# A change to a kernel

A Trainium2 kernel in raw Bass. Each change is traced through the code before it is run; then its result is given, and at the end why.

## The inputs

From the reference program:

~~~python
D_MODEL = 1024
BATCH = 1
SEQ = 1024
DEPTH = 1
CHUNK = 64
Q_BLOCK = 128
NORM_EPS = 1e-6
GDN_HEADS = 4
GDN_HEAD_DIM = 128
GDN_WIDTH = GDN_HEADS * GDN_HEAD_DIM
CONV_WIDTH = 4
MLA_HEADS = 8
MLA_NOPE_DIM = 64
MLA_ROPE_DIM = 32
MLA_V_DIM = 64
MLA_Q_RANK = 256
MLA_KV_RANK = 128
MLA_WIDTH = MLA_HEADS * MLA_V_DIM
ROPE_THETA = 10000.0
MIX_WIDTH = GDN_WIDTH + MLA_WIDTH
D_FF = 4 * D_MODEL
IN_SIZES = (GDN_WIDTH, GDN_WIDTH, GDN_WIDTH, GDN_WIDTH, GDN_HEADS, GDN_HEADS,
            MLA_Q_RANK, MLA_KV_RANK, MLA_ROPE_DIM)
IN_WIDTH = 4 * GDN_WIDTH + 2 * GDN_HEADS + MLA_Q_RANK + MLA_KV_RANK + MLA_ROPE_DIM
CONV_WIDTH_2 = 512
CONV_GROUPS = 8
CONV_TAPS = 3
N_HEADS = 8
HEAD_DIM = 64
ATTN_WIDTH = N_HEADS * HEAD_DIM
D_FF_2 = 4 * D_MODEL
N_MOD = 6
EPS = 1e-6
IN_COLS = 3 * CONV_WIDTH_2 + 3 * ATTN_WIDTH + 2 * D_MODEL
_drawn_inputs = setup_inputs
def setup_inputs(seed=0):
    out = dict(first_inputs(seed))
    for name, value in second_inputs(seed + 1).items():
        if name != "x":
            out[name + "_2"] = value
    return out
def setup_inputs(seed=0):
    import zlib
    import numpy as np
    out = dict(_drawn_inputs(seed))
    spreads = {}
    factors = {'q_norm': 3.555,
     'b_ada_2': 5.437,
     'g_post_mix_2': 4.236,
     'g_pre_mlp_2': 4.196,
     'g_post_mlp_2': 4.137}
    for name, (base, spread) in spreads.items():
        noise = np.random.default_rng([zlib.crc32(name.encode()), seed]).standard_normal(out[name].shape)
        drawn = base * np.exp(spread * noise) if base else spread * noise
        out[name] = __import__('jax').numpy.asarray(drawn.astype(out[name].dtype))
    for name, factor in factors.items():
        out[name] = (out[name] * factor).astype(out[name].dtype)
    return out
~~~

## The kernel

This version passes the check below. Parts that the changes do not touch are left out, as marked.

~~~python
import math
from contextlib import ExitStack
import concourse.bass as bass
import numpy as np
from concourse import mybir
F32 = mybir.dt.float32
F32R = mybir.dt.float32r
I32 = mybir.dt.int32
ALU = mybir.AluOpType
ACT = mybir.ActivationFunctionType
AX_X = mybir.AxisListType.X
P = 128
# ... lines 13 to 19 left out
GDN_HEADS = 4
CHUNK = 64
# ... lines 22 to 42 left out
SB_DIM = 64
# ... lines 44 to 125 left out
SB_ORDERS = ((3, 4, 2, 5, 1, 6, 0, 7),) * 3 + ((3, 4, 2, 7, 1, 6, 0, 5),)
# ... lines 127 to 188 left out
def sb_runs(i, half):
    tiles = sorted(SB_ORDERS[i][4 * half:4 * half + 4])
    cuts = [n for n in range(4) if n == 0 or tiles[n] != tiles[n - 1] + 1] + [4]
    return [(tiles[a] * P, a * P, (b - a) * P) for a, b in zip(cuts, cuts[1:])]
# ... lines 193 to 195 left out
GDN_PAIRS = NT // 2
GDN_BLOCKS = 2 * GDN_HEADS // 2
# ... lines 198 to 200 left out
def gdn_half(g):
    return slice(g * CHUNK, (g + 1) * CHUNK)
# ... lines 203 to 205 left out
MLA_BANKS = (1, 3, 1, 3, 7, 7)
MLA_FIRST_BANKS = (7, 0, 1, 2, 3, 6)
# ... lines 208 to 222 left out
TWO_PI_MID = math.floor((TWO_PI - 6.28125) * 2 ** 21) / 2 ** 21
TWO_PI_PARTS = (6.28125, TWO_PI_MID, TWO_PI - 6.28125 - TWO_PI_MID)
ROUND = 1.5 * 2.0 ** 23
PI_BELOW = 3.1415925
# ... lines 227 to 234 stand in the diff
C_QUARTER = C_SIGN + 1
C_QUARTER_ANGLE = C_QUARTER + 1
N_CONST = C_QUARTER_ANGLE + 1
V_MIXPRE, V_FFNPRE, V_QN, V_KVN, V_CONV = 0, 8, 16, 18, 19
# ... lines 239 to 244 left out
def constants():
    c = np.zeros((P, N_CONST), np.float32)
    r, k = np.arange(P)[:, None], np.arange(P)[None, :]
    same = r // CHUNK == k // CHUNK
    c[:, C_ID:C_ID + P] = r == k
    c[:, C_ONES:C_ONES + P] = 1.0
    c[:, C_CSUM:C_CSUM + P] = same & (r <= k)
# ... lines 252 to 258 stand in the diff
    j = np.arange(ROPE // 2)
    freq = (ROPE_THETA ** (-2.0 * j / ROPE)).astype(np.float32)
    c[:, C_FREQ] = np.tile(freq, 8)
    c[0:2 * ROPE, C_SIGN] = 1.0
# ... lines 263 to 266 left out
class Ring:
    SLOTS = 4
    def __init__(self, sem, total, raws, his, los, after=None):
# ... lines 270 to 294 left out
    def split(self, pool, n0, trips, j, width=1024):
# ... lines 296 to 302 left out
        pool.tensor_tensor(self.lo[s][:, 0:width], self.raw[r][:, 0:width], self.hi[s][:, 0:width].bitcast(F32),
                           ALU.subtract).then_inc(self.split_done, 1)
    def split_high(self, act, j):
        r, s = j % self.nraw, j % self.nslab
        act.wait_ge(self.raw_full[r], self.fills[r] * 16 + 16 * (j // self.nraw) + 16)
        act.copy(self.hi[s][:], self.raw[r][:]).then_inc(self.hi_done, 1)
    def split_low(self, dve, j):
        r, s = j % self.nraw, j % self.nslab
        dve.wait_ge(self.hi_done, self.base + j + 1)
        dve.tensor_tensor(self.lo[s][:], self.raw[r][:], self.hi[s][:].bitcast(F32), ALU.subtract).then_inc(self.split_done, 1)
# ... lines 313 to 329 left out
def two_blocks(nc, d, out):
    ctx = ExitStack()
    with ctx:
        sems = {}
        def sem(name):
            first = LATER[name][0] if name in LATER else name
            if first not in sems:
                sems[first] = ctx.enter_context(nc.semaphore(first))
            return sems[first]
        SB0 = 16512
        def sb(name, kb, shape, dt=F32):
            t = nc.alloc_sbuf_tensor_at(name, list(shape), dt, offset=SB0 + int(kb * 1024))
            return t
        consts = sb("consts", 0, [P, N_CONST])
# ... lines 344 to 385 left out
        q_f = [[sb(f"q_feat{x}{h}", kb, [P, SEQ]) for h, kb in enumerate(kbs)] for x, kbs in enumerate(((57, 29), (185, 189)))]
        k_f = [[sb(f"k_feat{x}{h}", kb, [P, SEQ]) for h, kb in enumerate(kbs)] for x, kbs in enumerate(((61, 33), (193, 45)))]
        probs = [sb(f"probs{i}", kb, [P, SEQ]) for i, kb in enumerate((9, 13, 17, 25))]
        probs_t = [sb(f"probs_t{i}", kb, [P, HALF]) for i, kb in enumerate((41, 43, 199.25, 201.25))]
# ... lines 390 to 409 left out
        g_blk = sb("g_by_block", 198, [P, 6, NT, GDN_BLOCKS])
        G_CUM, G_KEY, G_EPS, G_EG, G_CD, G_CV = range(6)
# ... lines 412 to 414 left out
        ea_b = sb("exp_a_log", 207.4375, [P, GDN_HEADS])
        def head_tile(name, kb):
            return sb(name, kb, [P, GDN_HEADS, P])
        def tile_pair(name, kb):
# ... lines 419 to 438 stand in the diff
        o_rstd = sb("o_rstd", 189.0625, [P, GDN_BLOCKS])
        up_raw = [sb(f"up_raw{s}", kb, [P, KD, 2 * P]) for s, kb in enumerate((9, 65))]
        up_hi = [sb(f"up_hi{s}", 25 + 4 * s, [P, 4, P], F32R) for s in range(UP_SLOTS)]
# ... lines 442 to 444 left out
        up_part = [{p: sb(f"up_part{s}_{p}", kb + 2 * n, [P, HALF]) for n, p in enumerate((1, 6, 7))} for s, kb in enumerate((193, 199))]
        up_hid = [sb(f"up_hid{s}", kb, [P, 2, SEQ]) for s, kb in enumerate((81, 185))]
        ada_part = [sb(f"ada_part{i}", kb, [P, P]) for i, kb in enumerate((3, 3.5, 8.25, 207))]
        up_temp = sb("up_temp", 89, [P, KD, SEQ])
        act_lo_f = sb("act_lo_f32", 89, [P, KD, SEQ])
        t_ops = {kind: sb(f"t_ops_{kind}", kb, [P, 2, 4, 4, 256], F32R) for kind, kb in (("t23", 153), ("t4", 57))}
        t_sums = {kind: sb(f"t_sums_{kind}", kb, [P, 2, 4, 4, 256]) for kind, kb in (("t23", 153), ("t4", 57))}
        t_vals = [[sb(f"t_vals{h}{n}", kb, [P, 4, HALF]) for n, kb in enumerate(kbs)] for h, kbs in enumerate(((199, 65), (199, 185)))]
        down_a = {n: sb(f"down_a{n}", kb, [P, 4, HALF])[:] for n, kb in ((11, 25), (12, 33), (21, 153), (22, 161), (0, 49))}
        down_b = {n: sb(f"down_b{n}", kb, [P, 4, HALF])[:] for n, kb in ((11, 9), (21, 41), (12, 169), (22, 177), (0, 185))}
        down_ops = [{kind: sb(f"down_{kind}{s}", kb + 16 * s, [P, 4, HALF], F32R)[:] for kind, kb in (("s_hi", 89), ("s_lo", 97), ("t_hi", 121), ("t_lo", 129))}
# ... lines 456 to 463 left out
        n3_vals = [[sb(f"n3_vals{h}{n}", kb, [P, 4, HALF]) for n, kb in enumerate(kbs)] for h, kbs in enumerate(((193, 65), (185, 17)))]
        v2_out = [sb(f"v2_out{h}", kb, [P, 4, HALF]) for h, kb in enumerate((81, 65))]
# ... lines 466 to 472 left out
        v2 = [sb(f"v2_tok{i}", kb, [P, NT, 2, SB_DIM]) for i, kb in enumerate((9, 49, 53, 57))]
        q2 = [sb(f"q2_feat{i}", kb, [P, SEQ]) for i, kb in enumerate((17, 25, 33, 41))]
        k2 = [sb(f"k2_feat{i}", kb, [P, SEQ]) for i, kb in enumerate((21, 29, 37, 45))]
# ... lines 476 to 485 left out
        ps = ctx.enter_context(nc.psum_tensor("ps", [P, 8, HALF], F32))
# ... lines 487 to 533 left out
        def by_block(rows, q):
            return rows.rearrange("p (h q c) -> p h q c", h=2, q=2)[:, :, q, :]
# ... lines 536 to 602 left out
        block = ctx.enter_context(nc.Block())
        @block.sync
        def _(sp):
# ... lines 606 to 612 left out
            sp.dma_start(consts[:], d["consts"]).then_inc(sem("consts_in"), 16)
# ... lines 614 to 672 left out
            def ffn_loads(run, ring, up, down):
# ... lines 674 to 695 left out
                for u in range(FFN_STEPS):
                    tiles = ada_tiles(u - 1) if run == 0 and u else ()
# ... lines 698 to 818 left out
        def _(pool):
# ... lines 820 to 830 left out
            def norm_rstd(tag, tiles):
                for t in tiles:
# ... lines 833 to 858 left out
                .then_inc(sem("qk_norm_done"), 1)
            pch.link(pool.tensor_scalar(g_rk[:], ss_gdn[:, :, 1 + GDN_HEADS:1 + 2 * GDN_HEADS], 1.0, 4 * EPS,
                                        ALU.mult, ALU.add))
            expo = half_neg[:, 0:NT * GDN_HEADS].rearrange("p (t h) -> p t h", h=GDN_HEADS)
# ... lines 863 to 875 stand in the diff
                pool.tensor_tensor(s_dec[:], state[c][:], e_last[:, 2 * i + a, c, :].unsqueeze(2).broadcast_to([P, GDN_HEADS, P]),
                                   ALU.mult).then_inc(sem("s_dec_done"), 1)
            def gdn_out_rstd(i, a):
                pool.wait_ge(sem("o_ss_done"), 2 * i + a + 2)
                pool.sem_inc(sem("wait_carrier"), 1)
                pool.tensor_tensor(o_ms[:], o_ss[:], g_blk[:, G_EPS, 2 * i + a, :], ALU.add).then_inc(sem("o_ms_done"), 1)
                pool.wait_ge(sem("o_ms_done"), 2 * i + a + 1)
                pool.tensor_tensor(o_rstd[:], o_ms[:], half_neg[:, 0:GDN_HEADS], ALU.pow).then_inc(sem("o_rstd_done"), 1)
            def gdn_pair(i):
# ... lines 885 to 888 left out
                for n in range(1, 5):
# ... lines 890 to 893 left out
                    if n == 1:
                        for a in range(2):
                            pool.tensor_tensor(e_d[i % 2][a][:], e_d[i % 2][a][:], each_block(C_CSUM64), ALU.mult)\
                                .then_inc(sem("p_decay_done"), 1)
# ... lines 898 to 940 left out
        def _(pe):
# ... lines 942 to 1040 left out
            decay_sum(3, C_ONES, slice(CHUNK, P)).then_inc(sem("cumsum_prod"), 1)
# ... lines 1042 to 1160 left out
            def chunk_cols(i, a, c):
                return slice((2 * i + a) * P + c * CHUNK, (2 * i + a) * P + (c + 1) * CHUNK)
            def block_products(bank, lhs, rhs, width, signal):
                for h, c, g in gdn_blocks():
                    n = 2 * h + c
# ... lines 1166 to 1171 stand in the diff
                    pe.wait_ge(sem("g_scales_done"), 2)
                elif i and a == 0:
                    pe.wait_ge(sem("gdn_turn_read"), 6 * i - 6)
                elif i:
                    pe.wait_ge(sem("a_t_done"), 2 * i + 1)
                for h in range(2):
                    for g in range(2):
                        la = g_la[:, t, 2 * g + h:2 * g + h + 1].broadcast_to([P, CHUNK])
                        pe.matmul(ps[gdn_half(g), b, (2 + h) * P:(3 + h) * P], la, consts[:, C_CSUM:C_CSUM + P],
                                  start=True, stop=True)
                k = lambda h, c, rows, n: qkv[:, GDN_HEADS + h, chunk_cols(i, a, c)]
                block_products(b, k, k, CHUNK, "kk_prod")
            def gdn_state_products(i, k):
# ... lines 1185 to 1187 left out
                for h in range(2):
                    for g in range(2):
                        mm = pe.matmul(ps[gdn_half(g), 5, h * P:(h + 1) * P], w_t[a][:, 2 * g + h, c * CHUNK:(c + 1) * CHUNK],
                                       state[c][:, 2 * g + h, :], start=True, stop=True)
                mm.then_inc(sem("ws_prod"), 1)
                for h in range(2):
                    for g in range(2):
                        mm = pe.matmul(ps[gdn_half(g), 6, (2 + h) * P:(3 + h) * P], qkv[:, 2 * g + h, chunk_cols(i, a, c)],
                                       state[c][:, 2 * g + h, :], start=True, stop=True)
                mm.then_inc(sem("qs_prod"), 1)
            def gdn_state_update(i, k, last=False):
                a, c = k // 2, k % 2
                pe.wait_ge(sem("v_new_done"), 4 * i + k + 1)
# ... lines 1201 to 1217 stand in the diff
                if a:
                    pe.wait_ge(sem("gdn_turn_read"), 6 * i + 1)
                elif i:
                    pe.wait_ge(sem("state_done"), 4 * i + 1)
# ... lines 1222 to 1224 left out
                block_products(5, lambda h, c, rows, n: qkv[:, 2 * GDN_HEADS + h, chunk_cols(i, a, c)],
                               lambda h, c, rows, n: ident, P, "gdn_turned")
                if a:
                    pe.wait_ge(sem("gdn_turn_read"), 6 * i + 2)
                block_products(6, lambda h, c, rows, n: qkv[:, GDN_HEADS + h, chunk_cols(i, a, c)],
                               lambda h, c, rows, n: qkv[:, h, chunk_cols(i, a, c)], CHUNK, "gdn_turned")
                if a:
                    pe.wait_ge(sem("gdn_turn_read"), 6 * i + 3)
                elif i < GDN_PAIRS - 1:
                    pe.wait_ge(sem("a_t_done"), 2 * i + 4)
                block_products(4, lambda h, c, rows, n: qkv[:, GDN_HEADS + h, chunk_cols(i, a, c)],
                               lambda h, c, rows, n: ident, P, "gdn_turned")
            def gdn_pair(i):
                more = i < GDN_PAIRS - 1
                if i:
                    pe.wait_ge(sem("wu_done"), 4 * i)
                for n in range(1, len(LEVELS)):
                    old, f_old, last = t_slot(i, n - 1), (n - 1 + i) % 2, n == len(LEVELS) - 1
                    if more and n in (2, 4):
                        gdn_prepare(i + 1, n // 2 - 1)
                    if i and not last:
                        gdn_state_products(i - 1, n - 1)
                    for a in range(2):
                        pe.wait_ge(sem("level_done"), 10 * i + (2 * (n - 1) + a + 1))
# ... lines 1249 to 1271 stand in the diff
                    pe.wait_ge(sem("gdn_turn_read"), 6 * i + 3 * a + 3)
                    if a:
                        pe.wait_ge(sem("wu_done"), 4 * i + 1)
                    for c in range(2):
                        for h in range(2):
                            for g in range(2):
                                mm = pe.matmul(ps[:, 2 + g, h * P + c * CHUNK:h * P + (c + 1) * CHUNK], k_w[a][gdn_half(g), 2 * h + c, :],
                                               t_r[t_slot(i, 5)][a][gdn_half(g), 2 * h + c, :], start=True, stop=True)
                    mm.then_inc(sem("wu_prod"), 1)
                    block_products(a, lambda h, c, rows, b: t_r[t_slot(i, 5)][a][rows, b, :],
                                   lambda h, c, rows, b: v_b[a][rows, b, :], P, "wu_prod")
# ... lines 1283 to 1490 left out
            def sb_scores(i, u, f):
# ... lines 1492 to 1501 left out
                for h in range(2):
                    rows = slice(h * SB_DIM, (h + 1) * SB_DIM)
                    pe.matmul(ps[:, 2 * (q % 2) + h, 0:w], qf[rows, t * P:(t + 1) * P],
                              kf[rows, f * HALF:f * HALF + w], start=True, stop=True).then_inc(sem("sb_scores"), 1)
# ... lines 1506 to 1594 left out
        def _(act):
# ... lines 1596 to 1612 left out
            def norm_full(tag, h, hi, scale=None, bias=None, nk=KD, ks=None):
                for k in ks or range(nk):
                    n = h * nk + k
                    bank = ps[:, turn_bank(tag, h, k), :]
# ... lines 1617 to 1624 left out
            for h, tiles in enumerate((EARLY, LATE)):
# ... lines 1626 to 1628 left out
                if h == 0:
                    act.wait_ge(sem("vec_turned"), 1)
                    act.copy(vec[:], ps[:, 4, 0:N_VEC]).then_inc(sem("vec_cols_done"), 1)
                    act.copy(vec2[:], ps[:, 4, 256:256 + N_VEC2]).then_inc(sem("vec_cols_done"), 1)
# ... lines 1633 to 1642 left out
            for t in range(NT):
# ... lines 1644 to 1647 left out
                act.copy(lat[:, t, 0:TAIL_W], ps[:, t, 0:TAIL_W]).then_inc(sem("lat_done"), 1)
            for t in range(NT):
# ... lines 1650 to 1652 left out
                act.activation(lat_junk[t % 2][:, 0:Q_RANK], lat[:, t, LAT_CQ:LAT_CKV], ACT.Square,
                               accum_out=lat_ss[:, t:t + 1]).then_inc(sem("lat_sq_done"), 1)
                act.activation(lat_junk[t % 2][:, Q_RANK:], lat[:, t, LAT_CKV:LAT_KR], ACT.Square,
                               accum_out=lat_ss[:, NT + t:NT + t + 1]).then_inc(sem("lat_sq_done"), 1)
# ... lines 1657 to 1665 left out
            def conv_panel(i, j):
# ... lines 1667 to 1673 left out
                act.copy(xpad[:, CONV_W - 1 + HALF:], ps[:, b + 1, :]).then_inc(sem("conv_in_done"), 1)
# ... lines 1675 to 1699 left out
            act.copy(g_cum[:].rearrange("p t h -> p (t h)"), ps[:, 7, n_gh:2 * n_gh]).then_inc(sem("cumsum_done"), 1)
            act.copy(g_tot[:].rearrange("p t h -> p (t h)"), ps[:, 7, 2 * n_gh:3 * n_gh]).then_inc(sem("cumsum_done"), 1)
# ... lines 1702 to 1717 left out
            def mla_exp(i, s, before):
# ... lines 1719 to 1723 left out
                act.activation(probs[s % SB_SLOTS][:, 0:n], ps[:, 2 * h:2 * h + 2, :].rearrange("p b n -> p (b n)")[:, 0:n],
                               ACT.Exp, bias=sm_neg[:, h, t:t + 1], scale=scale, accum_out=sm_sum[:, h, t:t + 1])\
                    .then_inc(sem("mla_exp_done"), 1)
            def mla_probs_out(i, s):
                for n, g in enumerate(sb_groups(s)):
# ... lines 1729 to 1732 left out
                    act.copy(probs_t[g % 4][:, 0:w], ps[:, 4 + g % 2, 0:w]).then_inc(sem("mla_pt_done"), 1)
            def mla_out(i, half):
                act.wait_ge(sem("mla_pv"), NT * i + 4 * half + 4)
                act.copy(o_f[:, i, half * HALF:(half + 1) * HALF], ps[:, 6, :]).then_inc(sem("mla_o_copied"), 1)
# ... lines 1737 to 1750 left out
            for t, b in enumerate(V_BANKS):
                act.wait_ge(sem("v_prod"), t + 1)
                act.copy(v_t[:, t, :, :].rearrange("p h e -> p (h e)"), ps[:, b, :]).then_inc(sem("v_done"), 1)
# ... lines 1754 to 1757 left out
            mla_out(MLA_PAIRS - 1, 1)
            def gdn_flat(tile):
                return tile[:].rearrange("p h t -> p (h t)")
            def gdn_squares(i, a):
# ... lines 1762 to 1768 stand in the diff
            def gdn_inter(i, k):
                a, c = k // 2, k % 2
                act.wait_ge(sem("qs_prod"), 4 * i + k + 1)
                act.wait_ge(sem("o_taken"), 2 * i + a)
                for h in range(2):
                    n = 2 * h + c
                    ins = act.activation(o_i[a][:, n, :], ps[:, 6, (2 + h) * P:(3 + h) * P], ACT.Copy,
                                         scale=g_blk[:, G_EG, 2 * i + a, n:n + 1])
                ins.then_inc(sem("o_inter_done"), 1)
            def gdn_decay(i, a):
                b, e = GDN_FIRST_BANKS[a] if i == 0 else 4, e_d[i % 2][a]
                act.wait_ge(sem("kk_prod"), 2 * i + a + 2)
                for n in range(GDN_BLOCKS):
                    ins = act.activation(e[:, n, :], block_bank(b, 1)[:, n, :], ACT.Relu,
# ... lines 1783 to 1786 left out
            def gdn_pair(i):
                more = i < GDN_PAIRS - 1
                for n in range(1, len(LEVELS)):
                    if i and n < len(LEVELS) - 1:
# ... lines 1791 to 1797 stand in the diff
                        gdn_decay(i + 1, n // 2)
                if i:
                    gdn_squares(i - 1, 1)
                for a in range(2):
                    act.wait_ge(sem("wu_prod"), 4 * i + 2 * a + 1)
                    act.copy(w_t[a][:].rearrange("p (g h) t -> p g (h t)", g=2), ps[:, 2:4, 0:2 * P]).then_inc(sem("wu_done"), 1)
                    act.wait_ge(sem("wu_prod"), 4 * i + 2 * a + 2)
                    act.copy(gdn_flat(u_s[a]), ps[:, a, :]).then_inc(sem("wu_done"), 1)
# ... lines 1806 to 1810 left out
            def mla_hi(i):
                act.copy(mixt_hi[:, GDN_HEADS + i, :], o_f[:, i, :]).then_inc(sem("mla_o_copied"), 1)
# ... lines 1813 to 1825 left out
            def up_hi_part(run, ring, u, p):
# ... lines 1827 to 1833 left out
                act.copy(up_hi[slot][:], up_source(u, p)).then_inc(sem("up_hi_done"), 1)
            def t_values(run, pre, h, ks, scale, bias):
                for k in ks:
                    bank = ps[:, turn_bank(pre, h, k), :]
# ... lines 1838 to 1847 left out
            def t_hi_part(run, pre, h, p):
# ... lines 1849 to 1854 left out
                act.copy(t_operand(p, 0, h, t_ops, act_hi), src).then_inc(sem("t_hi_done"), 1)
            def out_projection(ring, run, post, pre, scale, bias=None):
                def take(half, c, t):
# ... lines 1858 to 1861 left out
                    act.copy(acc[:, 4 * half + t, c * HALF:(c + 1) * HALF], ps[:, 4 * c + t, :]).then_inc(sem("mixed_done"), 1)
                def early_copy(n, p):
                    act.wait_ge(sem("early_prod"), FROM["early_prod"] + 7 * run + UP_EARLY.index(p) + 1)
                    bank = ps[:, up_bank(0, p), 0:256]
                    if p == 4:
                        act.activation(up_temp[:, 6, 768:], bank, ACT.Relu).then_inc(sem("early_copied"), 1)
                        act.wait_ge(sem("early_copied"), FROM["early_copied"] + 4 * run + 4)
                        act.activation(up_temp[:, 6, 768:], up_temp[:, 6, 768:], ACT.Square).then_inc(sem("early_squared"), 1)
                    else:
                        act.copy(up_temp[:, 4 + n, HALF:768], bank).then_inc(sem("early_copied"), 1)
# ... lines 1872 to 1932 left out
            def ffn_up(run, ring, pre):
# ... lines 1934 to 1941 left out
                def copy(u, p):
                    n = COPY_AT[u, p]
                    bank = ps[:, up_bank(u, p), :]
                    cols = slice(0 if u else 256, HALF)
                    act.wait_ge(sem("up_prod"), FROM["up_prod"] + n0 + UP_AT[u, p] + 1)
                    if p == 4:
                        if u >= 2:
                            hid_stored(act, run, u - 2)
                        to = hid_cols(u, 1, 0) if u else up_hid[0][:, 1, HALF:HALF + 256]
                        src = bank.rearrange("p (h c) -> p h c", h=2) if u else bank[:, cols]
                        act.activation(to, src, ACT.Relu).then_inc(sem("up_copied"), 1)
                        act.wait_ge(sem("up_copied"), FROM["up_copied"] + c0 + n)
                        act.activation(to, to, ACT.Square).then_inc(sem("up_squared"), 1)
                    else:
                        if u >= 2:
                            act.wait_ge(sem("up_out"), FROM["up_out"] + o0 + OUT_AT[u - 2, {1: 2, 6: 3, 7: 5}[p]])
                        act.copy(up_part[u % 2][p][:, cols], bank[:, cols]).then_inc(sem("up_copied"), 1)
# ... lines 1959 to 1965 left out
                for n, (u, p) in enumerate(UP_ORDER):
# ... lines 1967 to 1974 left out
                    if run == 0:
                        for m in ada_step_tile(u, p):
                            scale_ada(m)
                        if (u, p) == (FFN_STEPS - 1, 7):
                            act.wait_ge(sem("ada_used"), ADA_TILES + 2)
                            act.copy(mod[:], ps[:, 6, 0:ADA_TILES]).then_inc(sem("ada_read"), 1)
                store(FFN_STEPS - 1)
            def down_hi(run, i):
# ... lines 1983 to 1993 left out
                act.copy(down_ops[i % 2]["s_hi"], down_a[a]).then_inc(sem("down_hi"), 1)
# ... lines 1995 to 1998 left out
                act.copy(down_ops[i % 2]["t_hi"], down_b[b]).then_inc(sem("down_hi"), 1)
# ... lines 2000 to 2040 left out
            def it_hi(h, p):
                act.wait_ge(sem("it_sum"), FROM["it_sum"] + IN_T_AT[h, p])
                act.copy(t_operand(p, 0, h, t_ops, act_hi), t_operand(p, 1, h, t_sums, act_lo_f)).then_inc(sem("it_hi"), 1)
            def in_high(n):
# ... lines 2045 to 2050 left out
                act.copy(up_hi[n % UP_SLOTS][:], in_source(u, p)).then_inc(sem("in_hi"), 1)
            def v2_take(h):
                for t in range(4 * h, 4 * h + 4):
# ... lines 2054 to 2057 left out
                    act.copy(v2_out[h][:, t % 4, :], ps[:, t % 4 if h else 4 + t, :]).then_inc(sem("v2_done"), 1)
# ... lines 2059 to 2074 left out
            def in_copy(u, p):
                bank = ps[:, in_bank(u, p), :]
                act.wait_ge(sem("in_prod"), FROM["in_prod"] + IN_AT[u, p] + 1)
                if p == 4:
                    in_hid_free(act, u)
                    func = ACT.Sigmoid if u >= IN_GATES else ACT.Copy
                    act.activation(hid_cols(u, 1, 0), bank.rearrange("p (h c) -> p h c", h=2), func).then_inc(sem("in_copied"), 1)
                else:
                    if u >= 2:
                        act.wait_ge(sem("in_out"), FROM["in_out"] + IN_OUT_AT[u - 2, {1: 2, 6: 3, 7: 5}[p]])
                    act.copy(up_part[u % 2][p][:], bank).then_inc(sem("in_copied"), 1)
# ... lines 2086 to 2125 left out
            def sb_weights_out(i, s):
                for n, g in enumerate(sb_turns(s)):
# ... lines 2128 to 2131 left out
                    act.copy(sb_at[g % SB_AT_SLOTS][:, 0:w], ps[:, SB_TURN_BANKS[g % 2], 0:w]).then_inc(sem("sb_at_done"), 1)
# ... lines 2133 to 2137 left out
            def o2_high(i):
                act.wait_ge(sem("sb_o_done"), 2 * i + 4)
                act.copy(o2_hi[i][:], o2[:, i, :]).then_inc(sem("o2_hi_done"), 1)
            def sb_step(step):
# ... lines 2142 to 2152 left out
                if 5 <= step < 5 + CONV2_PANELS:
                    c = step - 5
                    act.wait_ge(sem("y_in"), FROM["y_in"] + 16)
                    act.copy(y_hi[:, c, :], y_in[:, c, :]).then_inc(sem("c2_hi_done"), 1)
# ... lines 2157 to 2162 left out
            def merged_high(k):
                act.wait_ge(sem("m_done"), k + 1)
                act.copy(act_hi[:, k, :], merged[:, k, :]).then_inc(sem("merged_hi_done"), 1)
# ... lines 2166 to 2182 left out
        def _(dve):
            ch = Chain(dve, sem("dve_chain"))
            def norm_split(tag, h, hi, lo, gain=None, nk=KD, ks=None):
                cols = slice(h * HALF, (h + 1) * HALF)
                for k in ks or range(nk):
                    n = h * nk + k
                    bank, upper = ps[:, turn_bank(tag, h, k), :], hi[:, k, cols].bitcast(F32)
# ... lines 2190 to 2305 left out
            dve.tensor_tensor(g_ekd[:], g_tot[:], g_cum[:], ALU.subtract).then_inc(sem("g_tail_done"), 1)
# ... lines 2307 to 2310 left out
            def mla_rotate(i, n):
                cols = slice(n * HALF, (n + 1) * HALF)
                bank = ps[:, MLA_BANKS[2 + n] if i else MLA_FIRST_BANKS[2 + n], :]
# ... lines 2314 to 2371 left out
            for c in range(2):
                for g in range(2):
                    ins = dve.tensor_copy(g_blk[gdn_half(g), :, :, c::2].rearrange("p s t h -> p (s t) h"),
                                          g_tok[gdn_half(c), :, 2 * g:2 * g + 2])
# ... lines 2376 to 2382 left out
            def by_head(cols):
                return cols.unsqueeze(2).broadcast_to([P, GDN_HEADS, P])
            def each_head(mask):
                return consts[:, mask:mask + P].unsqueeze(1).broadcast_to([P, GDN_HEADS, P])
            def bank(n):
                return ps[:, n, :].rearrange("p (h t) -> p h t", h=GDN_HEADS)
            def by_block(scale, t, n=P):
                return g_blk[:, scale, t, :].unsqueeze(2).broadcast_to([P, GDN_BLOCKS, n])
            def each_block(mask):
                return consts[:, mask:mask + CHUNK].unsqueeze(1).broadcast_to([P, GDN_BLOCKS, CHUNK])
            def block_bank(b, half=0):
                return ps[:, b, 2 * P * half:2 * P * (half + 1)].rearrange("p (n t) -> p n t", n=GDN_BLOCKS)
            def gdn_system(i, a):
                e, at, tr = e_d[i % 2][a], a_t[i % 2][a], t_r[t_slot(i, 0)][a]
                b = GDN_FIRST_BANKS[a] if i == 0 else 4
                dve.wait_ge(sem("decay_done"), 2 * i + a + 1)
                ch.link(dve.tensor_tensor(e[:], e[:], by_block(G_KEY, 2 * i + a, CHUNK), ALU.mult))
                dve.wait_ge(sem("kk_prod"), 2 * i + a + 2)
                dve.tensor_tensor(at[:], block_bank(b), e[:], ALU.mult).then_inc(sem("a_t_done"), 1)
                dve.wait_ge(sem("a_t_done"), 2 * i + a + 1)
                ch.link(dve.tensor_tensor(tr[:], at[:], each_block(C_LEVEL), ALU.mult))
                dve.tensor_tensor(tr[:], each_block(C_ID64), tr[:], ALU.subtract).then_inc(sem("tr0_done"), 1)
            def gdn_first_turn(i, a):
                dve.wait_ge(sem("tr0_done"), 2 * i + a + 1)
                dve.transpose(t_f[i % 2][a][:].rearrange("p n t -> p (n t)"), t_r[t_slot(i, 0)][a][:].rearrange("p n t -> p (n t)"))\
# ... lines 2408 to 2414 stand in the diff
                dve.wait_ge(sem("ws_prod"), 4 * i + k + 1)
                dve.tensor_tensor(v_n[:], u_s[a][:, c::2, :], ps[:, 5, 0:2 * P].rearrange("p (h e) -> p h e", h=2), ALU.subtract)\
                    .then_inc(sem("v_new_done"), 1)
            def gdn_new_state(i, k):
                dve.wait_ge(sem("ds_prod"), 4 * i + k + 1)
                dve.wait_ge(sem("s_dec_done"), 4 * i + k + 1)
                dve.tensor_tensor(state[1 - k % 2][:].rearrange("p (g h) e -> p g (h e)", g=2),
                                  s_dec[:].rearrange("p (g h) e -> p g (h e)", g=2), ps[:, 5:7, 0:2 * P], ALU.add)\
                    .then_inc(sem("state_done"), 1)
            def gdn_take_out(i, a):
                dve.wait_ge(sem("o_prod"), 2 * i + a + 1)
                dve.wait_ge(sem("o_inter_done"), 4 * i + 2 * a + 2)
                dve.tensor_tensor(o_s[:], bank(7), o_i[a][:], ALU.add).then_inc(sem("o_taken"), 1)
            def gdn_out(i, a):
                t = 2 * i + a
                dve.wait_ge(sem("o_rstd_done"), t + 1)
                for c in range(2):
                    for g in range(2):
                        ins = dve.tensor_tensor(o_n[gdn_half(c), 2 * g:2 * g + 2, :], o_s[gdn_half(g), c::2, :],
                                                o_rstd[gdn_half(g), c::2].unsqueeze(2).broadcast_to([CHUNK, 2, P]), ALU.mult)
                ch.link(ins)
                dve.tensor_tensor(mix[:, t, 0:GDN_W].rearrange("p (h e) -> p h e", h=GDN_HEADS), o_n[:],
                                  gate[:, t, :].rearrange("p (h e) -> p h e", h=GDN_HEADS), ALU.mult)\
                    .then_inc(sem("gdn_out_done"), 1)
                dve.wait_ge(sem("gdn_out_done"), t + 1)
            def gdn_scaled(i, a):
                t = 2 * i + a
                dve.wait_ge(sem("gdn_turned"), 6 * i + 3 * a + 1)
# ... lines 2443 to 2458 stand in the diff
                        gdn_system(i + 1, n // 2 - 1)
                    if i >= 2 and n == 1:
                        gdn_out(i - 2, 1)
                    if last:
                        gdn_scaled(i, 0)
                    if i and not last:
                        gdn_new_state(i - 1, n - 1)
# ... lines 2466 to 2481 stand in the diff
                    if i and n == 4:
# ... lines 2483 to 2492 stand in the diff
                gdn_new_values(GDN_PAIRS - 1, k)
                if k == 0:
                    gdn_out(GDN_PAIRS - 2, 1)
# ... lines 2496 to 2504 left out
            def mla_low(i):
                dve.wait_ge(sem("mla_o_copied"), 2 * MLA_PAIRS + i + 1)
                dve.tensor_tensor(mixt_lo[:, GDN_HEADS + i, :], o_f[:, i, :], mixt_hi[:, GDN_HEADS + i, :].bitcast(F32), ALU.subtract)\
# ... lines 2508 to 2514 left out
            def post_norm(tag, row, tiles, ready=None):
                for t in tiles:
# ... lines 2517 to 2556 left out
            def t_total(run, pre, h, p):
# ... lines 2558 to 2566 left out
                dve.tensor_tensor(added(p), x, y, ALU.subtract).then_inc(sem("t_sum_done"), 1)
# ... lines 2568 to 2640 left out
            def ffn_up(run, ring):
# ... lines 2642 to 2646 left out
                def output(u, p):
# ... lines 2648 to 2653 left out
                    bank, part_t = ps[:, up_bank(u, first), :], up_part[u % 2][part]
                    if u:
                        h = hid_cols(u, j, q)
                        bank, other = (x.rearrange("p (h c) -> p h c", h=2) for x in (bank, part_t[:]))
                    else:
                        h, bank, other = up_hid[0][:, j, HALF + 256 * q:HALF + 256 * (q + 1)], bank[:, 256:], part_t[:, 256:]
# ... lines 2660 to 2662 left out
                    dve.tensor_tensor(h, bank, other, ALU.add).then_inc(sem("up_out"), 1)
# ... lines 2664 to 2694 left out
            def down_t(run, c, s):
# ... lines 2696 to 2701 left out
                dve.tensor_tensor(down_b[out], down_b[x], down_b[y], ALU.subtract).then_inc(sem("down_t_sum"), 1)
# ... lines 2703 to 2818 left out
            def it_low(h, p):
                dve.wait_ge(sem("it_hi"), FROM["it_hi"] + IN_T_AT[h, p])
                dve.tensor_tensor(t_operand(p, 1, h, t_ops, act_lo), t_operand(p, 1, h, t_sums, act_lo_f),
                                  t_operand(p, 0, h, t_ops, act_hi).bitcast(F32), ALU.subtract).then_inc(sem("it_lo"), 1)
# ... lines 2823 to 2867 left out
            def in_output(u, p):
# ... lines 2869 to 2872 left out
                bank, other = (x.rearrange("p (h c) -> p h c", h=2) for x in (ps[:, in_bank(u, p), :], up_part[u % 2][part][:]))
                dve.tensor_tensor(hid_cols(u, j, q), bank, other, ALU.add).then_inc(sem("in_out"), 1)
# ... lines 2875 to 2913 left out
            def sb_mask(i, u):
                q, col = sb_piece(u, u % 2), SB_ORDERS[i][u] * P % HALF
                diagonal = ps[:, 2 * (q % 2):2 * (q % 2) + 2, col:col + P]
# ... lines 2917 to 2934 left out
            def o2_low(i):
                dve.wait_ge(sem("o2_hi_done"), i + 1)
                dve.tensor_tensor(o2_lo[:, i, :], o2[:, i, :], o2_hi[i][:].bitcast(F32), ALU.subtract).then_inc(sem("o2_split"), 1)
            def sb_step(step):
# ... lines 2939 to 2949 left out
                if 5 <= step < 5 + CONV2_PANELS:
                    c = step - 5
                    dve.wait_ge(sem("c2_hi_done"), c + 1)
                    dve.tensor_tensor(y_lo[:, c, :], y_in[:, c, :], y_hi[:, c, :].bitcast(F32), ALU.subtract).then_inc(sem("c2_split"), 1)
# ... lines 2954 to 2961 left out
            def gate_diag(run):
                col = mod[:, (2 + 3 * run) * KD:(3 + 3 * run) * KD]
                dve.tensor_tensor(diag[:], consts[:, C_ID:C_ID + P].unsqueeze(1).broadcast_to([P, KD, P]),
                                  col.unsqueeze(2).broadcast_to([P, KD, P]), ALU.mult).then_inc(sem("gate_diag_done"), 1)
# ... lines 2966 to 3005 left out
~~~

## The check

Each version is built for the chip and then run in the instruction-level simulator with its race detector on. The run must end, and the outputs must be finite and agree with the reference within bounds. A version can fail by a data race, a semaphore race, a deadlock, NaN or inf, wrong values, a read of memory that it has not written, or a refusal by the build. The simulator fills memory that was never written with NaN and refuses most reads of bytes that still belong to an earlier tile. The race detector takes semaphore waits and drains, with what follows from them, as order. Queue order serves between TensorE's matmuls and transposes, except in the row-tile case below; on another engine it does not order a compute instruction's write after an earlier compute instruction's read, whatever the distance. It also counts as data races, when nothing orders them, two engines on one PSUM bank and 32-partition quadrant, reads included; two matmuls from different row tiles of one tiling mode into one bank and quadrant; and two Pool instructions in which different Q7 cores both read or both write the same 16 partitions, the cores being counted from each operand's start partition. A wait on an engine's compute instruction covers its earlier compute instructions. Most reads of SBUF or PSUM bytes last written under another tensor's name are refused, padding included.

## Change 1, to the kernel above

~~~diff
--- before.py
+++ after.py
@@ -227,8 +227,10 @@
 C_ID, C_ONES, C_CSUM, C_STRICT, C_CHUNK = 0, 128, 256, 384, 512
 LEVELS = (1, 2, 4, 8, 16, 32)
 C_LEVEL = 640
-C_ID64 = C_LEVEL + CHUNK * len(LEVELS)
+C_ID64 = C_LEVEL + CHUNK * (2 * len(LEVELS) - 1)
 C_CSUM64 = C_ID64 + CHUNK
+def level_mask(n, g):
+    return C_LEVEL + CHUNK * (2 * n - 1 + g if n else 0)
 C_KEYCAP = C_CSUM64 + CHUNK
 C_FREQ = C_KEYCAP + P
 C_SIGN = C_FREQ + 1
@@ -252,7 +254,9 @@
     c[:, C_STRICT:C_STRICT + P] = same & (k < r)
     c[:, C_CHUNK:C_CHUNK + P] = same
     for n, s in enumerate(LEVELS):
-        c[:, C_LEVEL + n * CHUNK:C_LEVEL + (n + 1) * CHUNK] = ((k[:, :CHUNK] // s) % 2 == 1) & (r % CHUNK // s == k[:, :CHUNK] // s - 1)
+        level = ((k[:, :CHUNK] // s) % 2 == 1) & (r % CHUNK // s == k[:, :CHUNK] // s - 1)
+        for g in range(2 if n else 1):
+            c[:, level_mask(n, g):level_mask(n, g) + CHUNK] = level & (r // CHUNK == g) if n else level
     c[:, C_KEYCAP:C_KEYCAP + P] = np.where(k < r, 0.0, SB_MASKED)
     c[:, C_ID64:C_ID64 + CHUNK] = r % CHUNK == k[:, :CHUNK]
     c[:, C_CSUM64:C_CSUM64 + CHUNK] = r % CHUNK <= k[:, :CHUNK]
@@ -419,20 +423,25 @@
             return [head_tile(f"{name}{a}", kb + 2 * a) for a in range(2)]
         def blocks(name, kb):
             return [sb(f"{name}{a}", kb + a, [P, GDN_BLOCKS, CHUNK]) for a in range(2)]
-        k_w, v_b, u_s, w_t, k_d, o_i = (tile_pair(n, kb) for n, kb in (
-            ("k_w", 25), ("v_b", 29), ("u", 41), ("w_T", 45), ("k_dec", 49), ("o_inter", 53)))
-        e_d, a_t, m_s, t_f = ([blocks(f"{n}{x}_", kb + 2 * x) for x in range(2)]
-                              for n, kb in (("decay", 89), ("a_T", 93), ("a_level", 97), ("t_inv", 101)))
+        k_w, v_b, u_s, w_t, o_i = (tile_pair(n, kb) for n, kb in (
+            ("k_w", 25), ("v_b", 29), ("u", 41), ("w_T", 45), ("o_inter", 53)))
+        k_d = [[head_tile(f"k_dec{a}_{g}", kb) for g, kb in enumerate(kbs)] for a, kbs in enumerate(((49, 51), (189.25, 194)))]
+        def diagonal(name, kb):
+            return sb(name, kb, [P, GDN_BLOCKS, 2, CHUNK])
+        e_d, a_t, t_f = ([blocks(f"{n}{x}_", kb + 2 * x) for x in range(2)]
+                         for n, kb in (("decay", 89), ("a_T", 93), ("t_inv", 101)))
+        m_s = [[diagonal(f"a_level{n + 1}_{a}", kb) for a, kb in enumerate(kbs)]
+               for n, kbs in enumerate(((33, 35), (37, 39), (97, 99), (67, 69), (71, 185)))]
         t_r = [blocks(f"t_inv_T{x}_", 105 + 2 * x) for x in range(3)]
-        y_s, p_t = blocks("level_y", 111), blocks("p_T", 113)
+        y_s = [diagonal(f"level_y{a}", 111 + 2 * a) for a in range(2)]
+        p_t = [diagonal(f"p_T{a}", 199 + 2 * a) for a in range(2)]
         def t_home(i):
             return (0, 2, 1)[i % 3]
         def t_slot(i, n):
             return (t_home(i), t_home(i - 1) if i else 1)[n % 2]
         state = tile_pair("state", 115)
         v_n = sb("v_new", 119, [P, 2, P])
-        s_dec, o_s, o_sq, o_n = (head_tile(n, kb) for n, kb in (
-            ("state_dec", 187), ("o_tok", 192), ("o_sq", 194), ("o_normed", 196)))
+        s_dec, o_s, o_n = (head_tile(n, kb) for n, kb in (("state_dec", 187), ("o_tok", 192), ("o_normed", 196)))
         e_last = sb("exp_g_last", 204.5, [P, NT, 2, GDN_HEADS])
         o_ss = sb("o_ss", 189, [P, GDN_BLOCKS])
         o_ms = sb("o_ms", 189.03125, [P, GDN_BLOCKS])
@@ -863,13 +872,20 @@
             pool.tensor_tensor(g_rk[:], g_rk[:], expo, ALU.pow).then_inc(sem("qk_norm_done"), 1)
             def each_block(mask):
                 return consts[:, mask:mask + CHUNK].unsqueeze(1).broadcast_to([P, GDN_BLOCKS, CHUNK])
+            def odd_blocks(block, n):
+                return block.rearrange("p b (q two s) -> p b q two s", two=2, s=LEVELS[n])[:, :, :, 1, :]
             def gdn_levels(i, n):
                 for a in range(2):
                     if i or n >= 3:
                         pool.wait_ge(sem("y_prod"), 10 * i + (2 * (n - 3) + a + 1))
                     pool.wait_ge(sem("a_t_done"), 2 * i + a + 1)
-                    pool.tensor_tensor(m_s[(n + i) % 2][a][:], a_t[i % 2][a][:], each_block(C_LEVEL + n * CHUNK), ALU.mult)\
-                        .then_inc(sem("level_done"), 1)
+                    if i == 0:
+                        pool.wait_ge(sem("diag_zeroed"), n if n == 1 else n + 1)
+                    for g in range(2):
+                        mask = odd_blocks(consts[:, level_mask(n, g):level_mask(n, g) + CHUNK].unsqueeze(1), n)
+                        ins = pool.tensor_tensor(odd_blocks(m_s[n - 1][a][:, :, g, :], n), odd_blocks(a_t[i % 2][a][:], n),
+                                                 mask.broadcast_to([P, GDN_BLOCKS, CHUNK // LEVELS[n] // 2, LEVELS[n]]), ALU.mult)
+                    ins.then_inc(sem("level_done"), 1)
             def gdn_decayed_state(i, k):
                 a, c = k // 2, k % 2
                 pool.wait_ge(sem("state_done"), 4 * i + k + 1)
@@ -1166,6 +1182,11 @@
                     mm = pe.matmul(ps[gdn_half(g), bank, n * width:(n + 1) * width], lhs(2 * g + h, c, gdn_half(g), n),
                                    rhs(2 * g + h, c, gdn_half(g), n), start=True, stop=True)
                 mm.then_inc(sem(signal), 1)
+            def diagonal_products(bank, lhs, rhs, signal):
+                for n in range(GDN_BLOCKS):
+                    mm = pe.matmul(ps[:, bank, n * CHUNK:(n + 1) * CHUNK], lhs[:, n, :, :].rearrange("p g t -> p (g t)"),
+                                   rhs[:, n, :], start=True, stop=True)
+                mm.then_inc(sem(signal), 1)
             def gdn_prepare(i, a):
                 b, t = GDN_FIRST_BANKS[a] if i == 0 else 4, 2 * i + a
                 if i == 0 and a == 0:
@@ -1201,17 +1222,16 @@
                 pe.wait_ge(sem("o_inter_done"), 4 * i + k + 1)
                 if not last:
                     for h in range(2):
-                        for g, m in ((0, 0), (1, 1), (0, 1), (1, 0)):
-                            mm = pe.matmul(ps[gdn_half(m), 5 + g, h * P:(h + 1) * P], k_d[a][gdn_half(g), 2 * h + c, gdn_half(m)],
-                                           v_n[gdn_half(g), h, :], start=True, stop=True)
+                        for g in range(2):
+                            mm = pe.matmul(ps[:, 5 + g, h * P:(h + 1) * P], k_d[a][g][:, 2 * h + c, :], v_n[:, h, :],
+                                           start=True, stop=True)
                     mm.then_inc(sem("ds_prod"), 1)
                 if c == 0:
                     pe.wait_ge(sem("o_taken"), 2 * i + a + 1)
                 for h in range(2):
-                    for g in range(2):
-                        n = 2 * h + c
-                        mm = pe.matmul(ps[gdn_half(g), 7, n * P:(n + 1) * P], p_t[a][gdn_half(g), n, :],
-                                       v_n[gdn_half(g), h, :], start=True, stop=True)
+                    n = 2 * h + c
+                    mm = pe.matmul(ps[:, 7, n * P:(n + 1) * P], p_t[a][:, n, :, :].rearrange("p g t -> p (g t)"), v_n[:, h, :],
+                                   start=True, stop=True)
                 if c:
                     mm.then_inc(sem("o_prod"), 1)
             def gdn_turns(i, a):
@@ -1249,23 +1269,15 @@
                         if n == 1:
                             pe.wait_ge(sem("t0_done"), 2 * i + a + 1)
                         else:
-                            pe.wait_ge(sem("t_done"), 8 * i + (2 * (n - 2) + a + 1))
-                        block_products(a, lambda h, c, rows, b: m_s[(n + i) % 2][a][rows, b, :],
-                                       lambda h, c, rows, b: t_f[f_old][a][rows, b, :], CHUNK, "y_prod")
+                            pe.wait_ge(sem("tr_done"), 8 * i + (2 * (n - 2) + a + 1))
+                        diagonal_products(a, m_s[n - 1][a], t_f[f_old][a], "y_prod")
                     if i and not last:
                         gdn_state_update(i - 1, n - 1)
                     if last:
                         gdn_turns(i, 0)
                     for a in range(2):
                         pe.wait_ge(sem("y_done"), 10 * i + (2 * (n - 1) + a + 1))
-                        if n > 1:
-                            pe.wait_ge(sem("tr_done"), 8 * i + (2 * (n - 2) + a + 1))
-                        if last:
-                            block_products(a, lambda h, c, rows, b: y_s[a][rows, b, :],
-                                           lambda h, c, rows, b: t_r[old][a][rows, b, :], CHUNK, "zt_prod")
-                        else:
-                            block_products(2 + a, lambda h, c, rows, b: t_r[old][a][rows, b, :],
-                                           lambda h, c, rows, b: y_s[a][rows, b, :], CHUNK, "z_prod")
+                        diagonal_products(a if last else 2 + a, y_s[a], t_r[old][a], "zt_prod" if last else "z_prod")
                 gdn_turns(i, 1)
                 for a in range(2):
                     pe.wait_ge(sem("t_last_done"), 2 * i + a + 1)
@@ -1762,7 +1774,7 @@
                 act.wait_ge(sem("o_taken"), 2 * i + a + 2)
                 act.wait_ge(sem("o_ss_done"), 2 * i + a + 1)
                 for n in range(GDN_BLOCKS):
-                    ins = act.activation(o_sq[:, n, :], o_s[:, n, :], ACT.Square, accum_out=o_ss[:, n:n + 1])
+                    ins = act.activation(o_n[:, n, :], o_s[:, n, :], ACT.Square, accum_out=o_ss[:, n:n + 1])
                 ins.then_inc(sem("o_ss_done"), 1)
             def block_bank(b, half=0):
                 return ps[:, b, 2 * P * half:2 * P * (half + 1)].rearrange("p (n t) -> p n t", n=GDN_BLOCKS)
@@ -1791,7 +1803,11 @@
                         gdn_inter(i - 1, n - 1)
                     for a in range(2):
                         act.wait_ge(sem("y_prod"), 10 * i + (2 * (n - 1) + a + 1))
-                        act.copy(y_s[a][:], block_bank(a)).then_inc(sem("y_done"), 1)
+                        if i == 0 and n == 1:
+                            act.wait_ge(sem("diag_zeroed"), 2)
+                        for g in range(2):
+                            ins = act.copy(y_s[a][gdn_half(g), :, g, :], block_bank(a)[gdn_half(g), :, :])
+                        ins.then_inc(sem("y_done"), 1)
                     if i and n == 3:
                         gdn_squares(i - 1, 0)
                     if more and n in (1, 3):
@@ -2408,7 +2424,7 @@
                     .then_inc(sem("t0_done"), 1)
             def gdn_level_turn(i, n, a):
                 dve.wait_ge(sem("t_done"), 8 * i + (2 * (n - 1) + a + 1))
-                dve.transpose(t_r[t_slot(i, n)][a][:].rearrange("p n t -> p (n t)"), t_f[(n + i) % 2][a][:].rearrange("p n t -> p (n t)"))\
+                dve.transpose(t_f[(n + i) % 2][a][:].rearrange("p n t -> p (n t)"), t_r[t_slot(i, n)][a][:].rearrange("p n t -> p (n t)"))\
                     .then_inc(sem("tr_done"), 1)
             def gdn_new_values(i, k):
                 a, c = k // 2, k % 2
@@ -2443,16 +2459,22 @@
                 dve.tensor_tensor(v_b[a][:], bank(5), by_block(G_CV, t), ALU.mult).then_inc(sem("gdn_turn_read"), 1)
                 dve.wait_ge(sem("gdn_turned"), 6 * i + 3 * a + 2)
                 dve.wait_ge(sem("p_decay_done"), t + 1)
-                dve.tensor_tensor(p_t[a][:], block_bank(6), e_d[i % 2][a][:], ALU.mult).then_inc(sem("gdn_turn_read"), 1)
+                for g in range(2):
+                    ins = dve.tensor_tensor(p_t[a][gdn_half(g), :, g, :], block_bank(6)[gdn_half(g), :, :],
+                                            e_d[i % 2][a][gdn_half(g), :, :], ALU.mult)
+                ins.then_inc(sem("gdn_turn_read"), 1)
                 dve.wait_ge(sem("gdn_turned"), 6 * i + 3 * a + 3)
                 dve.tensor_tensor(k_w[a][:], bank(4), by_block(G_EG, t), ALU.mult)
-                dve.tensor_tensor(k_d[a][:], bank(4), by_block(G_CD, t), ALU.mult).then_inc(sem("gdn_turn_read"), 1)
+                for g in range(2):
+                    ins = dve.tensor_tensor(k_d[a][g][gdn_half(g), :, :], bank(4)[gdn_half(g), :, :],
+                                            by_block(G_CD, t)[gdn_half(g), :, :], ALU.mult)
+                ins.then_inc(sem("gdn_turn_read"), 1)
             def gdn_pair(i):
                 more = i < GDN_PAIRS - 1
                 if i:
                     dve.wait_ge(sem("wu_prod"), 4 * i)
                 for n in range(1, len(LEVELS)):
-                    old, new, f_new, last = t_slot(i, n - 1), t_slot(i, n), (n + i) % 2, n == len(LEVELS) - 1
+                    old, new, last = t_slot(i, n - 1), t_slot(i, n), n == len(LEVELS) - 1
                     if i and not last:
                         gdn_new_values(i - 1, n - 1)
                     if more and n in (2, 4):
@@ -2466,16 +2488,14 @@
                     for a in range(2):
                         if last:
                             dve.wait_ge(sem("zt_prod"), 2 * i + a + 1)
-                            dve.wait_ge(sem("tr_done"), 8 * i + 6 + a + 1)
                             dve.tensor_tensor(t_r[new][a][:], t_r[old][a][:], block_bank(a), ALU.subtract).then_inc(sem("t_last_done"), 1)
                         else:
                             dve.wait_ge(sem("z_prod"), 8 * i + (2 * (n - 1) + a + 1))
-                            dve.tensor_tensor(t_f[f_new][a][:], t_f[1 - f_new][a][:], block_bank(2 + a), ALU.subtract)\
+                            dve.tensor_tensor(t_r[new][a][:], t_r[old][a][:], block_bank(2 + a), ALU.subtract)\
                                 .then_inc(sem("t_done"), 1)
+                            gdn_level_turn(i, n, a)
                     for a in range(2):
-                        if not last:
-                            gdn_level_turn(i, n, a)
-                        elif more:
+                        if last and more:
                             gdn_first_turn(i + 1, a)
                     if i and n == 2:
                         gdn_take_out(i - 1, 0)
@@ -2483,10 +2503,24 @@
                         gdn_out(i - 1, 0)
                         gdn_take_out(i - 1, 1)
                 gdn_scaled(i, 1)
+            def zeroed(tiles):
+                for tile in tiles:
+                    ins = dve.memset(tile[:], 0.0)
+                ins.then_inc(sem("diag_zeroed"), 1)
             dve.memset(state[0][:], 0.0).then_inc(sem("state_done"), 1)
+            gdn_system(0, 0)
+            zeroed(m_s[0])
+            gdn_first_turn(0, 0)
+            gdn_system(0, 1)
+            gdn_first_turn(0, 1)
+            zeroed(y_s)
+            for n in range(1, 5):
+                zeroed(m_s[n])
+            dve.memset(p_t[0][:], 0.0)
+            dve.memset(p_t[1][:], 0.0)
             for a in range(2):
-                gdn_system(0, a)
-                gdn_first_turn(0, a)
+                for g in range(2):
+                    dve.memset(k_d[a][g][:], 0.0)
             for i in range(GDN_PAIRS):
                 gdn_pair(i)
             for k in range(4):
~~~

### Trace

1. Hunks in order.
 - Constants: C_ID64 moves from 1024 to 640+64*11 = 1344; `level_mask(n, g)` is new; N_CONST goes from 1284 to 1604.
 - `constants()`: levels 1 to 5 get one mask per partition half.
 - Tiles: `k_d` becomes four tiles (49, 51, 189.25, 194); `m_s` becomes ten 2 KiB tiles; `y_s` (111, 113) and `p_t` (199, 201) become `[P, 4, 2, 64]`; `o_sq` goes.
 - Pool: `gdn_levels` writes odd column blocks only, with a wait on `diag_zeroed`.
 - PE: `diagonal_products`; full-height `ds` and `o` products; y waits on `tr_done`; every level forms the transposed update.
 - ACT: squares write `o_n`; `y_s` is copied in two halves.
 - DVE: turn reads `t_r` and writes `t_f`; `p_t` and `k_d` are written in halves; the subtract goes into `t_r`; memsets come at the start.

2. Masks. `level_mask(0, .)` is 640, which `gdn_system` reads as C_LEVEL. Level 1 sits at 704 and 768, level 5 at 1216 and 1280, ending at 1344 = C_ID64. The expression `level & (r // CHUNK == g) if n else level` parses as a conditional over the whole AND. The layout is consistent.

3. Space of `consts`: 1604*4 = 6416 bytes, ending at 6.27 KiB, formerly 5.02. `ada_part` at 3 and 3.5 covers columns 768 to 1023, level masks before and after the change. Tiles between 5.02 and 8.25 KiB are in left-out lines, so this stays undecided.

4. Space of the visible tiles. `m_s`: 33 to 41 lies between `v_b` (29 to 33) and `u` (41). 97 to 101 was the old `m_s`. 185 to 187 ends at `s_dec`. `k_d[1][0]` is 189.25 to 191.25, after `o_rstd` (ends 189.08) and before `o_tok` at 192. `k_d[1][1]` takes the old `o_sq`. `y_s` ends at 115 = `state`. `p_t` starts at 199, after `g_blk` (768 bytes, ends 198.75), and ends at 203, before `e_last` at 204.5. No overlap among printed GDN tiles; 67 to 73 shows none in that phase either.

5. Are the memsets racing with attention reads of those bytes (`k_feat` 33, `q_feat` 185 and 189, `probs_t` 199.25)? They follow `gdn_system(0, 0)`, which waits on `decay_done` 1. `gdn_decay` is defined, hence called, after `mla_out(MLA_PAIRS - 1, 1)` on ACT, which waited for the last `mla_pv`. A wait on an engine's compute instruction covers its earlier compute instructions, so the attention products have finished reading.

6. Zeroing counts. `diag_zeroed`: m_s[0] gives 1, y_s 2, m_s[1] 3, m_s[2] 4, m_s[3] 5, m_s[4] 6. Pool at n=1 waits 1; n=2 waits 3 for m_s[1]; n=5 waits 6 for m_s[4]. ACT waits 2 before its first `y_s` copy. One engine increments it, in order. Each tile is zeroed before its partial writes.

7. `gdn_levels` shapes. At n=1, `odd_blocks` gives [P,4,16,2]; the mask [P,1,16,2] broadcasts to [P, 4, 64//2//2=16, 2]. At n=5 it is [P,4,1,32]. Three free dims, all starting at partition 0; the Trainium skill states that a compute operand takes partitions from dim 0 and the later dims are element steps. SBUF only, which suits Pool. Values: for half g the other half's rows get a_t*0 = 0, and even column blocks remain zero, where the old mask was also zero.

8. Is `m_s`, no longer alternating by pair, overwritten early? For i=1, n=1, a=0 Pool waits `y_prod` 10-4+1 = 7, which is pair 0 level 4. PE read m_s[0] at count 1. For n=5, 10i+4+a+1 lies inside the new pair. The reuse is covered.

9. `diagonal_products`: lhs is [128, 128], rhs [128, 64], out `ps[:, bank, n*64:...]`, the four blocks filling 256 columns, as `block_bank(a)` reads. Row half g contributes only to output half g since the rest of lhs is zero. Same numbers as the two 64-row products, and no row tiles now meet.

10. The algebra. y = M^T F with F = t_f. Previously z = R^T y = F M^T F; now y^T R = R M R, its transpose, subtracted from R. The turn is 32x32 blocks only, as the Trainium skill states for VectorE. Through level 4 (s=16) the matrices are block-diagonal by 32, so F is the exact transpose; level 5 is not turned.

11. Level order. Level n y waits `tr_done` 8i+2(n-2)+a+1, the turn of level n-1; at n=5 it is 8i+7+a, the last of eight. `tr_done` follows `t_done` by `gdn_level_turn`'s own wait, so the z read of `t_r[old]` is also covered. DVE now issues subtract(a=0), turn(0), subtract(1), turn(1); counts 1, 2 fit both waits.

12. Overwrites in `t_r` and `t_f`. Level n writes slot(n), read before by PE z at level n-1, by the turn of n-2 and by DVE's subtract at level n-1. Its `z_prod` wait implies y of level n, which waited `tr_done` of n-1: all three reads are over. `t_f[(n+i)%2]` was read by y of level n-1, earlier on PE than z; matmuls complete in order by the skill's TensorE statement. At level 1 of pair 1, slot 0 was read by pair 0's `t_last`; DVE's `wu_prod` 4 wait covers it, since PE waited `t_last_done`. The removed `tr_done` wait on DVE in the last level is replaced by the turn's `t_done` wait.

13. PSUM. z of the next level writes bank 2+a after `tr_done`, hence after the subtract read it. zt writes bank a after `y_done`. The u product follows `t_last_done`. No two engines overlap on these banks.

14. `y_s` reuse: ACT's `y_prod` wait for level n covers z of level n-1, which precedes it on PE.

15. State and output products. `k_d[a][g]` has zeros outside half g, so `ps[:, 5 + g, h*P]` equals the old pair of half products. DVE had waited `ds_prod` for every k before `gdn_scaled` rewrites; for `p_t`, `gdn_take_out` waited `o_prod`. The unsignalled memsets of `p_t` and `k_d` precede `gdn_pair(0)`'s `t_done` waits, so the half writes are ordered after them. All half operands start on one partition (0 or 64).

16. `o_n` as scratch for squares. Does ACT overwrite while `gdn_out` reads? Squares of (i, a) wait `o_taken` for that tile; DVE runs `gdn_out` of the preceding tile earlier, ending with its `gdn_out_done` wait, as `o_s` has one buffer. Conversely `gdn_out` waits `o_rstd_done`, behind Pool's `o_ss_done` wait. Both directions hold.

17. Cycles. The start memsets wait for nothing. Level n needs level n-1 turns, Pool masks and ACT's `y_s` copy, and `gdn_state_update` waits keep their order. No cycle. `diag_zeroed` adds one semaphore; the total is not printed.

18. Forecast: a pass. The riskiest access is the single-buffered `m_s`, closed by `pool.wait_ge(sem("y_prod"), ...)`. What remains is the unseen space after `consts` and at 67 to 73 KiB.

Verdict before the run: it passes the check (chance of passing: 77 in 100).

### Result

The version passed the check. It also gave the right result on a Trainium2 chip.

## Why change 1 passed

A near version failed with a data race:

~~~text
RaceCondition: Serialization hazard (Pool instruction with Q7 core 0 reading SBUF partitions 64-79 then Pool instruction with Q7 core 4 reading SBUF partitions 64-79): the earlier instruction is Pool instruction #76 and engine Pool is only synchronized with Pool instructions through #68 when the current instruction issues; two Q7 cores both reading, or both writing, the same 16 SBUF partitions at the same time can corrupt data and hang the Pool engine (seen on trn2 hardware). Make the Pool engine wait for the earlier instruction's completion before it issues the current one.
Earlier instruction:
[cut]
~~~

From that version to this one:

~~~diff
--- before.py
+++ after.py
@@ -228,6 +228,8 @@
 LEVELS = (1, 2, 4, 8, 16, 32)
 C_LEVEL = 640
-C_ID64 = C_LEVEL + CHUNK * len(LEVELS)
+C_ID64 = C_LEVEL + CHUNK * (2 * len(LEVELS) - 1)
 C_CSUM64 = C_ID64 + CHUNK
+def level_mask(n, g):
+    return C_LEVEL + CHUNK * (2 * n - 1 + g if n else 0)
 C_KEYCAP = C_CSUM64 + CHUNK
 C_FREQ = C_KEYCAP + P
@@ -253,5 +255,7 @@
     c[:, C_CHUNK:C_CHUNK + P] = same
     for n, s in enumerate(LEVELS):
-        c[:, C_LEVEL + n * CHUNK:C_LEVEL + (n + 1) * CHUNK] = ((k[:, :CHUNK] // s) % 2 == 1) & (r % CHUNK // s == k[:, :CHUNK] // s - 1)
+        level = ((k[:, :CHUNK] // s) % 2 == 1) & (r % CHUNK // s == k[:, :CHUNK] // s - 1)
+        for g in range(2 if n else 1):
+            c[:, level_mask(n, g):level_mask(n, g) + CHUNK] = level & (r // CHUNK == g) if n else level
     c[:, C_KEYCAP:C_KEYCAP + P] = np.where(k < r, 0.0, SB_MASKED)
     c[:, C_ID64:C_ID64 + CHUNK] = r % CHUNK == k[:, :CHUNK]
@@ -879,8 +883,7 @@
                         pool.wait_ge(sem("diag_zeroed"), n if n == 1 else n + 1)
                     for g in range(2):
-                        rows = gdn_half(g)
-                        mask = odd_blocks(consts[rows, C_LEVEL + n * CHUNK:C_LEVEL + (n + 1) * CHUNK].unsqueeze(1), n)
-                        ins = pool.tensor_tensor(odd_blocks(m_s[n - 1][a][rows, :, g, :], n), odd_blocks(a_t[i % 2][a][rows, :, :], n),
-                                                 mask.broadcast_to([CHUNK, GDN_BLOCKS, CHUNK // LEVELS[n] // 2, LEVELS[n]]), ALU.mult)
+                        mask = odd_blocks(consts[:, level_mask(n, g):level_mask(n, g) + CHUNK].unsqueeze(1), n)
+                        ins = pool.tensor_tensor(odd_blocks(m_s[n - 1][a][:, :, g, :], n), odd_blocks(a_t[i % 2][a][:], n),
+                                                 mask.broadcast_to([P, GDN_BLOCKS, CHUNK // LEVELS[n] // 2, LEVELS[n]]), ALU.mult)
                     ins.then_inc(sem("level_done"), 1)
             def gdn_decayed_state(i, k):
~~~

The place most likely to break is the Pool loop over `g` in `gdn_levels`. A Pool compute instruction counts its Q7 cores from the operand's start partition. The near version used `rows = gdn_half(g)`, so for `g` = 1 its operands began at partition 64 and core 0 read partitions 64-79. A Pool instruction starting at partition 0 reads the same partitions through core 4. The message names exactly that pair of cores, with Pool synchronized with itself only through #68 when the earlier instruction was #76. The source lines of both instructions are cut off; the later one is likely a full-height one such as `pool.tensor_tensor(e_d[i % 2][a][:], ...)`.

This version keeps every operand of the loop at start 0: `m_s[n - 1][a][:, :, g, :]`, `a_t[i % 2][a][:]` and `consts[:, level_mask(n, g):...]`. The half is chosen by a zero mask, `level & (r // CHUNK == g)`, which costs five extra masks of 64 columns (C_ID64 goes from 1024 to 1344). Core k then serves the same 16 partitions in each of these instructions.

The core rule comes from the check's text and the message. The GPSIMD page supplies the related fact that consecutive Pool instructions are no barrier between cores.

The trace in hindsight. Step 7 came nearest: "all starting at partition 0" is the fact that decides the case, but it was used for operand legality and was not tied to the Q7 core rule. Step 18 put the main risk in single-buffered `m_s`, which step 8 closes correctly (count 7 against a read at count 1). "The start memsets wait for nothing" in step 17 holds only of waits of their own: the zeroing memsets queue on DVE behind the `decay_done` wait of `gdn_system(0, 0)`, as step 5 says. Steps 3, 4 and 18 leave the space after `consts` and at 67 to 73 KiB to left-out lines; step 5 relies on the unprinted increment of `decay_done`. The pass settles the space doubt for the simulator, and the correct result on a chip agrees.

To carry over. When a change splits Pool work by partition halves, check the start partition of every Pool operand against its Pool neighbours that touch the same partitions. Starts of 64 and 0 can put different Q7 cores on the same 16 partitions, a hazard when both instructions read or both write them, unless a completion wait or an explicit drain separates them.
